# A change to a kernel

A Trainium2 kernel in raw Bass. Each change is traced through the code before it is run; then its result is given, and at the end why.

## The inputs

From the reference program:

~~~python
D_MODEL = 1024
BATCH = 1
SEQ = 1024
DEPTH = 1
DEC_BATCH = 8
DEC_SEQ = 8
PAST_LEN = 8192
PAGE_SIZE = 128
D_MIX = D_MODEL
W_A = D_MIX // 2
W_B = D_MIX - W_A
H_A = 8
H_B = 8
HD_B = W_B // H_B
D_IN = 2 * W_A + 2 * W_B
D_FF = 4 * D_MODEL
CONV_A_WIDTH = 31
CONV_B_WIDTH = 4
RG_C = 8.0
EPS = 1e-6
kernel_name = "hymba_conformer_rglru_adaln_decoder_step"
_drawn_inputs = setup_inputs
def setup_inputs(seed: int = 0) -> dict:
    key = jax.random.key(seed)
    ks = jax.random.split(key, 40)
    f32 = jnp.float32
    def nrm(k, shape, scale):
        return jax.random.normal(k, shape, f32) * scale
    u = jax.random.uniform(ks[0], (DEPTH, W_B), f32, 0.9, 0.999)
    a_base = u ** (1.0 / RG_C)
    lru_lambda = jnp.log(a_base) - jnp.log1p(-a_base)
    return {
        "x_prompt": nrm(ks[1], (BATCH, SEQ, D_MODEL), 1.0),
        "x_sample": nrm(ks[2], (DEC_BATCH, DEC_SEQ, D_MODEL), 1.0),
        "c_prompt": nrm(ks[3], (BATCH, D_MODEL), 1.0),
        "c_sample": nrm(ks[4], (DEC_BATCH, D_MODEL), 1.0),
        "state_conv_a": nrm(ks[5], (DEPTH, DEC_BATCH, CONV_A_WIDTH - 1, W_A), 1.0),
        "state_conv_b": nrm(ks[6], (DEPTH, DEC_BATCH, CONV_B_WIDTH - 1, W_B), 1.0),
        "state_lru_h": nrm(ks[7], (DEPTH, DEC_BATCH, W_B), 0.5),
        "w_ada": nrm(ks[8], (DEPTH, D_MODEL, 6 * D_MODEL), D_MODEL ** -0.5),
        "b_ada": nrm(ks[9], (DEPTH, 6 * D_MODEL), 0.02),
        "g_mix": 1.0 + nrm(ks[10], (DEPTH, D_MODEL), 0.02),
        "w_in": nrm(ks[11], (DEPTH, D_MODEL, D_IN), D_MODEL ** -0.5),
        "b_in": nrm(ks[12], (DEPTH, D_IN), 0.02),
        "conv_a_w": nrm(ks[13], (DEPTH, CONV_A_WIDTH, W_A), CONV_A_WIDTH ** -0.5),
        "conv_a_b": nrm(ks[14], (DEPTH, W_A), 0.02),
        "ln_a_g": 1.0 + nrm(ks[15], (DEPTH, W_A), 0.02),
        "ln_a_b": nrm(ks[16], (DEPTH, W_A), 0.02),
        "conv_b_w": nrm(ks[17], (DEPTH, CONV_B_WIDTH, W_B), CONV_B_WIDTH ** -0.5),
        "conv_b_b": nrm(ks[18], (DEPTH, W_B), 0.02),
        "w_gate_a": nrm(ks[19], (DEPTH, H_B, HD_B, HD_B), HD_B ** -0.5),
        "b_gate_a": nrm(ks[20], (DEPTH, W_B), 0.02),
        "w_gate_x": nrm(ks[21], (DEPTH, H_B, HD_B, HD_B), HD_B ** -0.5),
        "b_gate_x": nrm(ks[22], (DEPTH, W_B), 0.02),
        "lru_lambda": lru_lambda,
        "w_out": nrm(ks[23], (DEPTH, D_MIX, D_MODEL), D_MIX ** -0.5),
        "g_ffn": 1.0 + nrm(ks[24], (DEPTH, D_MODEL), 0.02),
        "w_up": nrm(ks[25], (DEPTH, D_MODEL, D_FF), D_MODEL ** -0.5),
        "w_down": nrm(ks[26], (DEPTH, D_FF, D_MODEL), D_FF ** -0.5),
        "g_final": 1.0 + nrm(ks[27], (D_MODEL,), 0.02),
    }
def setup_inputs(seed=0):
    import zlib
    import numpy as np
    out = dict(_drawn_inputs(seed))
    spreads = {}
    factors = {'g_mix': 2.956,
     'conv_a_b': 8.0,
     'ln_a_g': 22.406,
     'ln_a_b': 23.601,
     'b_gate_a': 8.0,
     'b_gate_x': 8.0,
     'g_ffn': 3.649,
     'g_final': 9.787}
    for name, (base, spread) in spreads.items():
        noise = np.random.default_rng([zlib.crc32(name.encode()), seed]).standard_normal(out[name].shape)
        drawn = base * np.exp(spread * noise) if base else spread * noise
        out[name] = __import__('jax').numpy.asarray(drawn.astype(out[name].dtype))
    for name, factor in factors.items():
        out[name] = (out[name] * factor).astype(out[name].dtype)
    return out
~~~

## The kernel

This version passes the check below. Parts that the changes do not touch are left out, as marked.

~~~python
from contextlib import ExitStack
import concourse.bass as bass
from concourse import mybir
F32 = mybir.dt.float32
F32R = mybir.dt.float32r
ALU = mybir.AluOpType
ACT = mybir.ActivationFunctionType
AX = mybir.AxisListType
P = 128
D = 1024
KD = D // P
SEQ = 1024
NB, TB = 8, 8
SMP = NB * TB
TOK = SEQ + SMP
NT = SEQ // P + 1
WA = 512
J = WA // P
KA, KB = 31, 4
# ... lines 20 to 23 left out
NC = 3
CW = [CH, CH, TOK - 2 * CH]
PROMPT2 = SEQ - 2 * CH
GA_P = KA - 1 + SEQ
GA_S = KA - 1 + TB
GA_W = GA_P + NB * GA_S
RB_P = KB - 1 + SEQ
RB_S = KB - 1 + TB
RB_W = RB_P + NB * RB_S
STEPS_A = KA + 2
EPS = 1e-6
N_ROWS_PAR = 15
C_BIN, C_BADA, C_GMIX, C_GFFN, C_CAB, C_LNG, C_LNB, C_CBB, C_BGA, C_BGX, C_LAM, C_CBW = (
    0, 16, 64, 72, 80, 84, 88, 92, 96, 100, 104, 108)
N_PAR = C_CBW + KB * J
M_SHM, M_SCM, M_GTM, M_SHF, M_SCF, M_GTF = (8 * i for i in range(6))
# ... lines 40 to 46 stand in the diff
def trunk(nc, x_prompt, x_sample, c_prompt, c_sample, state_conv_a, state_conv_b, state_lru_h,
          w_ada, b_ada, g_mix, w_in, b_in, conv_a_w, conv_a_b, ln_a_g, ln_a_b, conv_b_w, conv_b_b,
          w_gate_a, b_gate_a, w_gate_x, b_gate_x, lru_lambda, w_out, g_ffn, w_up, w_down, g_final,
          y_prompt, y_sample, ca_prompt, cb_prompt, h_prompt, ca_sample, cb_sample, h_sample):
    ctx = ExitStack()
    with ctx:
# ... lines 53 to 65 left out
        def sem(name):
            return ctx.enter_context(nc.semaphore(name))
        ident = sb("ident", [P, P])
        mean_w = sb("mean_w", [P, P])
        par = sb("par", [P, N_PAR])
# ... lines 71 to 74 left out
        pick = sb("pick", [P, 9])
# ... lines 76 to 79 left out
        hb = sb("hb", [P, 2, J])
        k4 = sb("k4", [P, 2, J])
        sp = sb("sp", [P, 5, J])
# ... lines 83 to 85 left out
        raw = sb("raw", [P, 2, D])
# ... lines 87 to 91 left out
        w_hi = sb("w_hi", [P, 2, D], F32R)
        w_lo = sb("w_lo", [P, 2, D], F32R)
        stk = sb("stk", [P, KD, P], F32R)
        rx = shared([("conv_a_below", [P, J, TOK], F32), ("smp_prod", [P, 2, SMP, KA], F32)],
                    [("conv_a", [P, J, TOK], F32), ("gel", [P, J, TOK], F32)],
                    [("x2", [P, NT, D], F32)])
        conv_a, smp_prod, gel, x2 = rx["conv_a"], rx["smp_prod"], rx["gel"], rx["x2"]
        rh = shared([("ada0", [P, ADA0, KD, GW], F32)],
                    [("act_hi", [P, KD, TOK], F32R), ("act_lo", [P, KD, TOK], F32R)])
        ada0, act_hi, act_lo = rh["ada0"], rh["act_hi"], rh["act_lo"]
        rw = shared([("ld_sa", [120, 2, WA], F32), ("ld_c", [9, 2, D], F32),
                     ("ld_par", [P, 3, P], F32), ("ld_sb", [NB * (KB - 1), WA], F32)],
# ... lines 104 to 109 stand in the diff
        lru, ga, rec, sg, wb_hi, wb_lo = (rw[n] for n in ("lru", "ga", "rec", "sg", "wb_hi", "wb_lo"))
# ... lines 111 to 116 stand in the diff
        rt = shared([("sq", [P, J, CH], F32)], [("relu", [P, 2, CH], F32), ("relu2", [P, 2, CH], F32)],
                    [("stage", [P, 4, WA], F32)], [("raw_ada", [P, 2, 2 * GW], F32)], [("xn", [P, 2, D], F32)])
        raw_ada = rt["raw_ada"]
        sq, relu, relu2, stage, xn = rt["sq"], rt["relu"], rt["relu2"], rt["stage"], rt["xn"]
        ps = ctx.enter_context(nc.psum_tensor("ps", [P, 8, 512], F32))
        c_in, par_in, sa_in, wg_in = (sem(n) for n in ("c_in", "par_in", "sa_in", "wg_in"))
        x_in = [sem(f"x_in{t}") for t in range(NT)]
        ada0_in = [[sem(f"ada0_in{g}_{h}") for h in range(2)] for g in range(ADA0)]
        raw_in = [sem("raw_in0"), sem("raw_in1")]
        gf_in, stored = sem("gf_in"), sem("stored")
        ada_in = [sem("ada_in0"), sem("ada_in1")]
        staged_out = sem("staged_out")
        pool_set = sem("pool_set")
        pool_ord = sem("pool_ord")
# ... lines 131 to 137 stand in the diff
        std_done, xn_done = sem("std_done"), sem("xn_done")
        tr_done, hf_d, hf_a = sem("tr_done"), sem("hf_d"), sem("hf_a")
        nhi_done, nlo_done = sem("nhi_done"), sem("nlo_done")
        nlo_even, nlo_odd = sem("nlo_even"), sem("nlo_odd")
        sc_done = sem("sc_done")
        hi_ready, lo_ready = sem("hi_ready"), sem("lo_ready")
        strip_a, strip_b = sem("strip_a"), sem("strip_b")
        evac_a, evac_b = sem("evac_a"), sem("evac_b")
        ga_ready, conva_tap, convb_tap = sem("ga_ready"), sem("conva_tap"), sem("convb_tap")
        smp_ready, smp_sum = sem("smp_ready"), sem("smp_sum")
        gated, tails = sem("gated"), sem("tails")
        st_tr, st_cp = sem("st_tr"), sem("st_cp")
        gate_a, gate_x = sem("gate_a"), sem("gate_x")
        a_done, th_done, q_done, m_done, h_done, yb_done = (
            sem(n) for n in ("a_done", "th_done", "q_done", "m_done", "h_done", "yb_done"))
        k_done = sem("k_done")
        mean_done, xc_done, sq_done, var_done, sd_done, xs_done, sig_done, ya_done = (
            sem(n) for n in ("mean_done", "xc_done", "sq_done", "var_done", "sd_done", "xs_done",
# ... lines 156 to 173 left out
        rows = [P] * (NT - 1) + [SMP]
        a_t = [lru[:, j, :] for j in range(J)]
        m_t = [rec[:, j, 0:TOK] for j in range(J)]
        def wait(eng, s, value):
            if not isinstance(value, int) or value > 0:
                eng.wait_ge(s, value)
        def wait_apart(eng, s, value):
            eng.wait_ge(pool_set, 1)
            eng.wait_ge(s, value)
# ... lines 183 to 188 stand in the diff
        def _(sp):
            def load_x(t):
                src = x_prompt[0, t * P:(t + 1) * P, :] if t < NT - 1 else xs_rows
                sp.dma_start(x2[0:rows[t], t, :], src).then_inc(x_in[t], 16)
            def load_piece(n_ge, slot, src, view):
                wait(sp, lo_ready, n_ge)
                dst = raw_k[:, slot, :, :] if view else raw[:, slot, :]
                sp.dma_start(dst, src).then_inc(raw_in[slot], 16)
            def load_ada(m, i):
                wait(sp, ada_lo, 4 * m + i - 1)
                sp.dma_start(raw_ada[:, i % 2, :].rearrange("p (k n) -> p k n", n=GW),
                             wada_v[:, 2 * i:2 * i + 2, bass.ds(m * GW + ADA0 * GW, GW)]).then_inc(ada_in[i % 2], 16)
            sp.wait_ge(c_in, 32)
            for g in range(ADA0):
                for h in range(2):
                    sp.dma_start(ada0[:, g, 4 * h:4 * h + 4, :],
                                 wada_v[:, 4 * h:4 * h + 4, g * GW:(g + 1) * GW]).then_inc(ada0_in[g][h], 16)
# ... lines 206 to 215 left out
            def step(m, nxt, apart=WA):
                if nxt is not None:
                    for s in range(2):
                        load_piece(2 * m + s + 1, s, win_v[:, :, bass.ds(nxt + s * apart, P)], True)
                load_ada(m, 2)
                load_ada(m, 3)
                if nxt is not None:
                    load_ada(m + 1, 0)
                    load_ada(m + 1, 1)
# ... lines 225 to 263 left out
        def _(pool):
# ... lines 265 to 307 left out
            def step(m, glu, first, last):
                if not last:
                    strip_lo(2 * m + 2, 0, strip_a, NC * (m + 1))
                split_ada(4 * m + 2, 0)
                split_ada(4 * m + 3, 1)
                if glu and first:
                    product(m)
                    pool.wait_ge(sa_cp, 2)
                    pool.wait_ge(tr_done, NT)
                if not last:
                    strip_lo(2 * m + 3, 1, strip_b, NC * (m + 1))
                    split_ada(4 * m + 4, 0)
                if glu and not first:
                    product(m)
                if not last:
                    split_ada(4 * m + 5, 1)
                if glu:
                    sample_taps(m, m % 2)
# ... lines 326 to 373 left out
        def _(act):
            ordered = [0]
            def own(ins):
                ordered[0] += 1
                ins.then_inc(act_ord, 1)
                act.wait_ge(act_ord, ordered[0])
# ... lines 380 to 401 left out
            def norm(n, t, src, junk, wait_free):
                wait_free()
                r = rows[t]
                own(act.activation(junk[0:r, 0:D], src[0:r, t, :], ACT.Square, accum_out=ssq[0:r, 0, t:t + 1]))
                act.activation(ssq[0:r, 1, t:t + 1], ssq[0:r, 0, t:t + 1], ACT.Sqrt, scale=1.0 / D,
                               bias=eps[0:r, :]).then_inc(std_done, 1)
# ... lines 408 to 423 left out
            def strip_hi(n, slot, used, count):
                wait(act, used, count)
                hi(n, slot, w_hi[:, slot, :], 16 * (n // 2 + 1))
            def group_rows(g, bank):
                act.activation(ada_rows[:, :], ps[:, bank, :], ACT.Copy).then_inc(rows_out, 1)
            def group_out(g, bank, col):
                act.wait_ge(ada_tr, g + 1)
                for i in range(4):
                    last = act.activation(mod[:, bass.ds(4 * g + i, 1), :], ps[:, bank, col + 9 * i:col + 9 * i + 9].unsqueeze(1),
                                          ACT.Identity, bias=par[:, bass.ds(C_BADA + i + 4 * g, 1)])
                last.then_inc(ada_evac, 1)
            def ada_split(m, i):
                q, slot = 4 * m + i, i % 2
                wait_apart(act, ada_in[slot], 16 * (2 * m + i // 2 + 1))
                wait(act, ada_used, q - 1)
                act.activation(aw_hi[:, slot, :], raw_ada[:, slot, :],
                               ACT.Copy).then_inc(ada_hi, 1)
# ... lines 441 to 477 stand in the diff
                else:
                    act.activation(dst_p(c * CH, PROMPT2), ps[:, src_bank, 0:PROMPT2], func, bias=bias)
                    act.activation(dst_s, ps[:, src_bank, PROMPT2:PROMPT2 + SMP].rearrange("p (b t) -> p b t", t=TB),
                                   func, bias=bias).then_inc(done, 1)
            def value_out(c, bank, j):
                chunk_out(c, bank, lambda o, w: ga[:, j, KA - 1 + o:KA - 1 + o + w], ga_s[:, j, :, KA - 1:GA_S],
                          ACT.Identity, par[:, bass.ds(C_BIN + j, 1)], evac_a)
            def gate_out(c, bank, j):
                chunk_out(c, bank, lambda o, w: sg[:, o:o + w], sg[:, SEQ:TOK].rearrange("p (b t) -> p b t", t=TB),
                          ACT.Sigmoid, par[:, bass.ds(C_BIN + J + j, 1)], evac_b)
# ... lines 488 to 490 left out
            def gelu_out(c, bank, j, done):
                chunk_out(c, bank, lambda o, w: gel[:, j, o:o + w],
                          gel[:, j, SEQ:TOK].rearrange("p (b t) -> p b t", t=TB), ACT.Gelu_apprx_tanh,
                          par[:, bass.ds(C_BIN + 3 * J + j, 1)], done)
            def step(m, first, last, out_a, out_b):
                if not first:
                    wait_apart(act, ada_used, 4 * m)
                    group_rows(m + ADA0 - 1, 6)
                for c in range(NC):
                    if c == 2 and not first:
# ... lines 501 to 507 stand in the diff
                ada_split(m, 2)
                ada_split(m, 3)
                for c in range(NC):
                    wait_apart(act, strip_b, NC * m + c + 1)
                    out_b(c, (c + 1) % 2)
                if not last:
                    act.wait_ge(raw_in[1], 16 * (m + 2))
                    act.activation(w_hi[:, 1, :], raw[:, 1, :], ACT.Copy).then_inc(hi_ready, 1)
# ... lines 516 to 527 stand in the diff
            def gelu_step(q, last):
                def out_a(c, bank):
                    if q == 0 and c == 0:
                        act.wait_ge(smp_sum, J)
# ... lines 532 to 540 stand in the diff
            gelu_step(1, True)
            act.wait_ge(ada_used, 4 * 2 * J)
            group_rows(ADA_G - 1, 6)
            act.wait_ge(ada_tr, ADA_G)
            group_out(ADA_G - 1, 7, 0)
            act.wait_ge(k_done, 3 + 8)
            act.wait_ge(strip_b, NC * 2 * J)
            act.wait_ge(ada_used, 4 * 2 * J)
# ... lines 549 to 656 left out
            def mlp(b, last):
                n = W_MLP0 + 2 + 8 * b
                half = W_MLP0 // 2 + 1 + 4 * b
                def down(i, at, slot):
                    hi(n, slot, wb_hi[:, i, :], 16 * (half + at // 2 + 1))
                def strip(at, slot, count):
                    wait(act, up_done, count)
                    hi(n, slot, w_hi[:, slot, :], 16 * (half + at // 2 + 1))
# ... lines 665 to 705 left out
        def _(dve):
            ordered = [0]
            def own(ins):
                ordered[0] += 1
                ins.then_inc(dve_ord, 1)
                dve.wait_ge(dve_ord, ordered[0])
# ... lines 712 to 741 left out
            def modulate(n, t, scale, shift0, slot, free, lo_sem, slot_lo=None, free_lo=0):
# ... lines 743 to 747 left out
                if t < NT - 1:
# ... lines 749 to 751 left out
                    last.then_inc(hf_d, 1)
                    if lo_sem is not None:
                        dve.wait_ge(hf_a, hfa(n))
                else:
                    hs = hf[:, :, 0:SMP].rearrange("p k (b t) -> p k b t", t=TB)
                    src = ps[:, b:b + 2, :].rearrange("p a (k c) -> p (a k) c", c=P)[:, :, 0:SMP].rearrange(
# ... lines 758 to 762 left out
                    for k in range(KD):
                        last = dve.tensor_tensor(hs[:, k], hs[:, k],
                                                 mod[:, shift0 + k, 1:9].unsqueeze(2).broadcast_to([P, NB, TB]), ALU.add)
                    last.then_inc(hf_d, 1)
                if lo_sem is not None:
                    dve.wait_ge(nhi_done, n + 1)
# ... lines 769 to 798 stand in the diff
                    w = taps(k)
                    win, win_s = src[:, j, k:k + SEQ], src_s[:, j, :, k:k + TB]
                    if k == 0:
                        bias = par[:, bass.ds(bias_col + j, 1)]
                        dve.tensor_scalar(out[:, j, 0:SEQ], win, w, bias, ALU.mult, ALU.add).then_inc(done, 1)
                        dve.tensor_scalar(out_s, win_s, w, bias, ALU.mult, ALU.add).then_inc(done, 1)
                    else:
                        dve.wait_ge(done, 2 * width * j + 2 * k - 1 + base)
                        dve.scalar_tensor_tensor(out=out[:, j, 0:SEQ], in0=win, scalar=w, in1=out[:, j, 0:SEQ],
                                                 op0=ALU.mult, op1=ALU.add).then_inc(done, 1)
                        dve.wait_ge(done, 2 * width * j + 2 * k + base)
                        dve.scalar_tensor_tensor(out=out_s, in0=win_s, scalar=w, in1=out_s,
                                                 op0=ALU.mult, op1=ALU.add).then_inc(done, 1)
            acc = [ps[:, 2 + 2 * n:4 + 2 * n, :].rearrange("p a b -> p (a b)") for n in range(2)]
            def conv_a_tile(j):
                out, out_s, bias = conv_a[:, j, 0:SEQ], conv_a[:, j, SEQ:TOK], par[:, bass.ds(C_CAB + j, 1)]
                for k in range(KA):
                    w, win, a = caw[:, bass.ds(j + k * J, 1)], ga[:, j, k:k + SEQ], acc[k % 2]
                    if k == 0:
                        dve.tensor_scalar(a, win, w, bias, ALU.mult, ALU.add).then_inc(conva_tap, 1)
                    elif k == 1:
                        dve.tensor_scalar(a, win, w, None, ALU.mult).then_inc(conva_tap, 1)
                    else:
                        if k == KA // 4:
                            dve.wait_ge(smp_ready, j + 1)
                            dve.tensor_reduce(out_s, smp_prod[:, j % 2, :, :], AX.X, ALU.add).then_inc(smp_sum, 1)
                        dve.wait_ge(conva_tap, STEPS_A * j + k - 1)
                        dve.scalar_tensor_tensor(out=out if k == KA - 1 else a, in0=win, scalar=w, in1=a,
                                                 op0=ALU.mult, op1=ALU.add).then_inc(conva_tap, 1)
                dve.wait_ge(conva_tap, STEPS_A * j + KA)
                dve.tensor_tensor(out, out, acc[1], ALU.add).then_inc(conva_tap, 1)
                dve.wait_ge(smp_sum, j + 1)
# ... lines 831 to 839 stand in the diff
                    dve.wait_ge(out, NC * (J + 1) + NC * q)
                    j = 2 * q + s
                    conv(rec, rec_s, KB, lambda k: par[:, bass.ds(C_CBW + j + k * J, 1)], cb, j, convb_tap, C_CBB, 0)
            def over_tiles(ap, w):
                return ap.unsqueeze(1).broadcast_to([P, J, w])
            for c in range(NC):
                t0, w = c * CH, CW[c]
                dve.wait_ge(mean_done, c + 1)
                dve.tensor_tensor(conv_a[:, :, t0:t0 + w], conv_a[:, :, t0:t0 + w], over_tiles(ps[:, 2 + c, 0:w], w),
                                  ALU.subtract).then_inc(xc_done, 1)
# ... lines 850 to 889 left out
            def ya_lo(c):
# ... lines 891 to 893 left out
                ins = dve.tensor_tensor(act_lo[:, 0:J, t0:t0 + n], conv_a[:, :, t0:t0 + n],
                                        act_hi[:, 0:J, t0:t0 + n].bitcast(F32), ALU.subtract)
                if c == 2:
                    ins = dve.tensor_tensor(stk[:, 0:J, SMP:P], conv_a[:, :, SEQ:TOK],
# ... lines 898 to 925 left out
            def add_tile(t, bank, first):
                src = ps[:, bank:bank + 2, :].rearrange("p a b -> p (a b)")
# ... lines 928 to 951 left out
            def squares(b):
                for q in range(12):
# ... lines 954 to 961 left out
                    ins = dve.tensor_tensor(wb_lo[:, FI + i, cols], f[:, 0:n], wb_hi[:, FI + i, cols].bitcast(F32),
                                            ALU.subtract)
                    if c == 2:
                        ins = dve.tensor_tensor(stk[:, i, SMP:P], f[:, PROMPT2:CW[c]], stk[:, i, 0:SMP].bitcast(F32),
# ... lines 966 to 980 left out
            def final(t):
# ... lines 982 to 984 left out
                dve.scalar_tensor_tensor(out=x2[0:r, t, :], in0=x2[0:r, t, :], scalar=ssq[0:r, 2, t:t + 1],
                                         in1=raw[0:r, 0, :], op0=ALU.mult, op1=ALU.mult).then_inc(fin_y, 1)
# ... lines 987 to 991 left out
        def _(pe):
            mm = nc.tensor.matmul
            pe.wait_ge(pool_set, 1)
            pe.wait_ge(c_in, 32)
            for k in range(KD):
                last = nc.tensor.transpose(ps[:, 0, 9 * k:9 * k + 9], ld_c[0:9, 0, k * P:(k + 1) * P], ident[0:9, 0:9])
            last.then_inc(c_tr, 1)
            def ada_plain(g):
                for h in range(2):
                    pe.wait_ge(ada0_in[g][h], 16)
# ... lines 1002 to 1009 stand in the diff
            nc.tensor.transpose(ps[:, 1, 256:288], ld_par[0:32, 2, :], ident[0:32, 0:32])
            for j in range(J):
                last = nc.tensor.transpose(ps[:, 1, 288 + 24 * j:312 + 24 * j], ld_sb[:, j * P:(j + 1) * P],
                                           ident[0:24, 0:24])
            last.then_inc(par_tr, 1)
            pe.wait_ge(sa_in, 32)
            for h in range(2):
                for j in range(J):
# ... lines 1018 to 1060 stand in the diff
                    xh, xl = act_hi[:, k, c * CH:c * CH + CW[c]], act_lo[:, k, c * CH:c * CH + CW[c]]
                    out = ps[:, bank, 0:CW[c]]
                    mm(out, wh, xh, start=(k == 0), stop=False)
                    mm(out, wh, xl, start=False, stop=False)
                    last = mm(out, wl, xh, start=False, stop=(k == KD - 1))
                last.then_inc(done, 1)
            def mean(c, bank, src, done):
                for j in range(J):
                    last = mm(ps[:, bank, 0:CW[c]], mean_w[:, :], src(j), start=(j == 0), stop=(j == J - 1))
                last.then_inc(done, 1)
            def mean_a(c):
                if c == 0:
                    pe.wait_ge(conva_tap, STEPS_A * J)
                mean(c, 2 + c, lambda j: conv_a[:, j, c * CH:c * CH + CW[c]], mean_done)
            def var_a(c):
# ... lines 1076 to 1124 stand in the diff
            for j in range(J):
                pe.wait_ge(convb_tap, 2 * KB * (j + 1))
                for g, done, out in ((0, gate_a, evac_a), (1, gate_x, evac_b)):
                    for c in range(NC):
                        if j > 0:
                            pe.wait_ge(out, NC * (2 * J + j) - 2 + c)
                        mm(ps[:, 3 * g + c, 0:CW[c]], wg[:, g, j, :], cb[:, j, c * CH:c * CH + CW[c]],
                           start=True, stop=True).then_inc(done, 1)
            def turn_state(n, bank, r, src):
                wait(pe, st_cp, n - 1)
# ... lines 1135 to 1206 left out
            def mlp(b, first):
                n = W_MLP0 + 8 * b
                for i in range(FI):
                    at = (0, 1, 4, 7)[i]
# ... lines 1211 to 1245 left out
def hfa(n):
    return n + 1 - (n >= NT - 1) - (n >= 2 * NT - 1)
# ... lines 1248 to 1268 left out
~~~

## The check

Each version is built for the chip and then run in the instruction-level simulator with its race detector on. The run must end, and the outputs must be finite and agree with the reference within bounds. A version can fail by a data race, a semaphore race, a deadlock, NaN or inf, wrong values, a read of memory that it has not written, or a refusal by the build. The simulator fills memory that was never written with NaN and refuses most reads of bytes that still belong to an earlier tile. The race detector takes semaphore waits and drains, with what follows from them, as order. Queue order serves between TensorE's matmuls and transposes, except in the row-tile case below; on another engine it does not order a compute instruction's write after an earlier compute instruction's read, whatever the distance. It also counts as data races, when nothing orders them, two engines on one PSUM bank and 32-partition quadrant, reads included; two matmuls from different row tiles of one tiling mode into one bank and quadrant; and two Pool instructions in which different Q7 cores both read or both write the same 16 partitions, the cores being counted from each operand's start partition. A wait on an engine's compute instruction covers its earlier compute instructions. Most reads of SBUF or PSUM bytes last written under another tensor's name are refused, padding included.

## Change 1, to the kernel above

~~~diff
--- before.py
+++ after.py
@@ -40,7 +40,7 @@
 GW = 512
 ADA0 = 4
 ADA_G = 6 * D // GW
-AHEAD = 4
+ADA_PLAIN = 2
 C_LO = 32
 W_OUT0 = 16
 W_MLP0 = W_OUT0 + KD
@@ -104,6 +104,7 @@
                     [("lru", [P, J, TOK], F32), ("ga", [P, J, GA_W], F32), ("rec", [P, J, RB_W], F32),
                      ("sg", [P, TOK], F32), ("ada_rows", [P, GW], F32),
                      ("tail_p", [P, J, KA - 1], F32)],
+                    [("above_h", [P, J, TOK], F32), ("ada_h", [P, J, GA_W], F32R), ("ada_l", [P, J, RB_W], F32R)],
                     [("aw_hi", [P, 2, D], F32R), ("aw_lo", [P, 2, D], F32R)],
                     [("wb_hi", [P, KD, D], F32R), ("wb_lo", [P, KD, D], F32R)])
         ld_sa, ld_c, ld_par, ld_sb = (rw[n] for n in ("ld_sa", "ld_c", "ld_par", "ld_sb"))
@@ -111,6 +112,7 @@
         tail_p = rw["tail_p"]
         cb = ga[:, :, 0:TOK]
         ada_rows, aw_hi, aw_lo = rw["ada_rows"], rw["aw_hi"], rw["aw_lo"]
+        ada_h, ada_l = rw["ada_h"][:, :, KA - 1:KA - 1 + D], rw["ada_l"][:, :, KB - 1:KB - 1 + D]
         rg = shared([("gt_p", [P, D], F32), ("gt_s", [SMP, D], F32)],
                     [("wg", [P, 2, J, P], F32), ("rstd", [P, TOK], F32)])
         wg, rstd, gt_p, gt_s = rg["wg"], rg["rstd"], rg["gt_p"], rg["gt_s"]
@@ -131,7 +133,7 @@
         act_ord, dve_ord = sem("act_ord"), sem("dve_ord")
         c_sig, c_silu, c_tr, c_cp = sem("c_sig"), sem("c_silu"), sem("c_tr"), sem("c_cp")
         par_tr, par_cp, sa_tr, sa_cp = sem("par_tr"), sem("par_cp"), sem("sa_tr"), sem("sa_cp")
-        ada0_used = sem("ada0_used")
+        ada0_used, ada0_hi, ada0_lo, ada0_free = (sem(n) for n in ("ada0_used", "ada0_hi", "ada0_lo", "ada0_free"))
         ada_hi, ada_lo, ada_used = sem("ada_hi"), sem("ada_lo"), sem("ada_used")
         rows_out, ada_tr, ada_evac = sem("rows_out"), sem("ada_tr"), sem("ada_evac")
         c_zero = sem("c_zero")
@@ -183,6 +185,8 @@
         def up_bank(i, c):
             return 3 * (i % 2) + (c + 2) % NC
         def bank_pair(n):
+            if n < NT:
+                return (4, 2, 6)[n % 3]
             return 4 if n % 2 == 0 else 6
         block = ctx.enter_context(nc.Block())
         @block.sync
@@ -441,37 +445,45 @@
             def rows9(g):
                 act.wait_ge(ada0_used, g + 1)
                 act.activation(ada_rows[0:9, :], ps[0:9, 6 + g % 2, :], ACT.Copy).then_inc(rows_out, 1)
+            def ada0_high(e):
+                g, i = ADA_PLAIN + e // 4, e % 4
+                act.wait_ge(ada0_in[g][i // 2], 16)
+                wait(act, ada0_free, e - 3)
+                act.activation(ada_h[:, e % 4, :], ada0[:, g, 2 * i:2 * i + 2, :].rearrange("p a b -> p (a b)"),
+                               ACT.Copy).then_inc(ada0_hi, 1)
+            def norm_x(t):
+                norm(t, t, x2, sg, lambda: act.wait_ge(x_in[t], 16))
             act.wait_ge(pool_set, 3)
-            for g in range(ADA0):
-                for t in ((0,), (1, 2), (3, 4), (5, 6))[g]:
-                    norm(t, t, x2, sg, lambda: act.wait_ge(x_in[t], 16))
-                rows9(g)
-                if g == 0:
-                    act.wait_ge(par_cp, 1)
-                if g == ADA0 - 1:
-                    for s in range(2):
-                        strip_hi(s, s, strip_a, 0)
-                group_out(g, 0, P + 36 * g)
-            for t in range(7, NT):
-                norm(t, t, x2, sg, lambda: act.wait_ge(x_in[t], 16))
+            norm_x(0)
+            norm_x(1)
+            for e in range(4):
+                ada0_high(e)
+            norm_x(2)
+            rows9(0)
+            norm_x(3)
+            act.wait_ge(par_cp, 1)
+            group_out(0, 0, P)
+            norm_x(4)
+            rows9(1)
+            for e in range(4, 8):
+                ada0_high(e)
+                if e < 6:
+                    norm_x(e + 1)
+            group_out(1, 0, P + 36)
+            act.wait_ge(ada0_free, 4)
+            group_rows(2, 6)
+            norm_x(7)
+            act.wait_ge(ada0_free, 8)
+            group_out(2, 0, P + 72)
+            group_rows(3, 7)
+            norm_x(8)
+            group_out(3, 0, P + 108)
+            for s in range(2):
+                strip_hi(s, s, strip_a, 0)
             act.wait_ge(sc_done, 1)
-            for t in range(NT):
-                if t == NT - 1:
-                    act.wait_ge(pool_set, 5)
-                    for g, w in ((0, w_gate_a), (1, w_gate_x)):
-                        for half in range(2):
-                            at = slice(64 * half, 64 * half + 64)
-                            act.dma_start(wg[at, g, :, at],
-                                          w[0].rearrange("(j h) i o -> h i j o", h=2)[half]).then_inc(wg_in, 16)
+            act.wait_ge(sa_tr, 2)
+            def modulate_x(t):
                 modulate(t, t, sc_m, M_SHM, t % 2, nlo_odd if t % 2 else nlo_even, t // 2)
-            lam = par[:, C_LAM:C_LAM + J]
-            own(act.activation(sp[:, 0, :], lam, ACT.Abs))
-            act.activation(sp[:, 1, :], sp[:, 0, :], ACT.Exp, scale=-1.0).then_inc(k_done, 1)
-            act.wait_ge(k_done, 2)
-            act.activation(sp[:, 3, :], sp[:, 2, :], ACT.Ln).then_inc(k_done, 1)
-            act.wait_ge(sa_tr, 2)
-            ada_split(0, 0)
-            ada_split(0, 1)
             def chunk_out(c, src_bank, dst_p, dst_s, func, bias, done):
                 if c < 2:
                     act.activation(dst_p(c * CH, CH), ps[:, src_bank, 0:CH], func, bias=bias).then_inc(done, 1)
@@ -501,7 +513,7 @@
                         wait_apart(act, ada_tr, m + ADA0)
                         group_out(m + ADA0 - 1, 7, 0)
                     wait_apart(act, strip_a, NC * m + c + 1)
-                    out_a(c, 2 if first and c == 2 else c % 2)
+                    out_a(c, c % 2)
                 if not last:
                     act.wait_ge(raw_in[0], 16 * (m + 2))
                     act.activation(w_hi[:, 0, :], raw[:, 0, :], ACT.Copy).then_inc(hi_ready, 1)
@@ -516,12 +528,44 @@
                 if not last:
                     ada_split(m + 1, 0)
                     ada_split(m + 1, 1)
-            def glu_step(j, first):
+            def glu_step(j):
                 def out_b(c, bank):
                     if c == 0:
                         act.wait_ge(ga_ready, 2 * j + 1)
                     gate_out(c, bank, j)
-                step(j, first, False, lambda c, bank: value_out(c, bank, j), out_b)
+                step(j, False, False, lambda c, bank: value_out(c, bank, j), out_b)
+            def first_out(c):
+                act.wait_ge(strip_a, c + 1)
+                value_out(c, 0, 0)
+                act.wait_ge(strip_b, c + 1)
+                gate_out(c, 1, 0)
+            for t in range(6):
+                modulate_x(t)
+            act.wait_ge(ga_ready, 1)
+            first_out(0)
+            modulate_x(6)
+            modulate_x(7)
+            first_out(1)
+            modulate_x(8)
+            act.wait_ge(pool_set, 5)
+            for g, w in ((0, w_gate_a), (1, w_gate_x)):
+                for half in range(2):
+                    at = slice(64 * half, 64 * half + 64)
+                    act.dma_start(wg[at, g, :, at], w[0].rearrange("(j h) i o -> h i j o", h=2)[half]).then_inc(wg_in, 16)
+            first_out(2)
+            ada_split(0, 0)
+            ada_split(0, 1)
+            for s in range(2):
+                act.wait_ge(raw_in[s], 32)
+                act.activation(w_hi[:, s, :], raw[:, s, :], ACT.Copy).then_inc(hi_ready, 1)
+                if s == 0:
+                    ada_split(0, 2)
+                    ada_split(0, 3)
+            ada_split(1, 0)
+            ada_split(1, 1)
+            lam = par[:, C_LAM:C_LAM + J]
+            own(act.activation(sp[:, 0, :], lam, ACT.Abs))
+            act.activation(sp[:, 1, :], sp[:, 0, :], ACT.Exp, scale=-1.0).then_inc(k_done, 1)
             def rec_step(q):
                 step(q + J, False, False, lambda c, bank: rec_out(c, bank, 2 * q, evac_a),
                      lambda c, bank: rec_out(c, bank, 2 * q + 1, evac_b))
@@ -532,9 +576,10 @@
                     gelu_out(c, bank, 2 * q, evac_a)
                 step(q + J + J // 2, False, last, out_a,
                      lambda c, bank: gelu_out(c, bank, 2 * q + 1, evac_b))
-            glu_step(0, True)
             with act.Fori(1, J) as j:
-                glu_step(j, False)
+                glu_step(j)
+            act.wait_ge(k_done, 2)
+            act.activation(sp[:, 3, :], sp[:, 2, :], ACT.Ln).then_inc(k_done, 1)
             with act.Fori(0, J // 2) as q:
                 rec_step(q)
             gelu_step(0, False)
@@ -769,30 +814,32 @@
                     cols = slice(t * P, t * P + rows[t])
                     dve.tensor_tensor(act_lo[:, :, cols], hf[:, :, 0:rows[t]], act_hi[:, :, cols].bitcast(F32),
                                       ALU.subtract).then_inc(lo_sem, 1)
-            for t in range(NT):
+            def ada0_low(e):
+                g, i = ADA_PLAIN + e // 4, e % 4
+                dve.wait_ge(ada0_hi, e + 1)
+                dve.tensor_tensor(ada_l[:, e % 4, :], ada0[:, g, 2 * i:2 * i + 2, :].rearrange("p a b -> p (a b)"),
+                                  ada_h[:, e % 4, :].bitcast(F32), ALU.subtract).then_inc(ada0_lo, 1)
+            def scale_x(t):
                 scale_rows(t, t, x2, x2[0:rows[t], t, :])
+            scale_x(0)
+            scale_x(1)
+            for e in range(4):
+                ada0_low(e)
+            for t in range(2, 5):
+                scale_x(t)
+            for e in range(4, 8):
+                dve.wait_ge(ada0_free, e - 3)
+                ada0_low(e)
+                if e < 6:
+                    scale_x(e + 1)
+            scale_x(7)
+            scale_x(8)
             dve.wait_ge(ada_evac, ADA0)
             scales(sc_m, M_SCM, C_GMIX)
             dve.wait_ge(sc_done, 1)
             for t in range(NT):
                 modulate(t, t, sc_m, M_SHM, t % 2, t - 1, None if t % 2 else nlo_even, nlo_odd if t % 2 else nlo_even,
                          t // 2)
-            dve.wait_ge(par_cp, 1)
-            dve.wait_ge(k_done, 1)
-            e_, u_, ln_, w_ = (sp[:, n, :] for n in (1, 2, 3, 4))
-            dve.tensor_scalar(u_, e_, 1.0, None, ALU.add).then_inc(k_done, 1)
-            dve.wait_ge(k_done, 3)
-            own(dve.tensor_scalar(w_, u_, -1.0, None, ALU.add))
-            own(dve.tensor_tensor(e_, e_, w_, ALU.subtract))
-            own(dve.reciprocal(w_, u_))
-            own(dve.tensor_tensor(e_, e_, w_, ALU.mult))
-            own(dve.tensor_tensor(ln_, ln_, e_, ALU.add))
-            own(dve.tensor_scalar(w_, par[:, C_LAM:C_LAM + J], -1.0, 0.0, ALU.mult, ALU.max))
-            own(dve.tensor_tensor(ln_, ln_, w_, ALU.add))
-            dve.tensor_scalar(k4[:, 0, :], ln_, 4.0, None, ALU.mult).then_inc(k_done, 2)
-            dve.tensor_scalar(k4[:, 1, :], ln_, -4.0, None, ALU.mult).then_inc(k_done, 2)
-            dve.tensor_scalar(hb[:, 0, :], par[:, C_BGA:C_BGA + J], 0.5, None, ALU.mult).then_inc(k_done, 2)
-            dve.tensor_scalar(hb[:, 1, :], par[:, C_BGX:C_BGX + J], 0.5, None, ALU.mult).then_inc(k_done, 2)
             def conv(src, src_s, width, taps, out, j, done, bias_col, base):
                 out_s = out[:, j, SEQ:TOK].rearrange("p (b t) -> p b t", t=TB)
                 for k in range(width):
@@ -831,9 +878,27 @@
                 dve.tensor_scalar(out_s, out_s, bias, None, ALU.add).then_inc(conva_tap, 1)
                 dve.wait_ge(conva_tap, STEPS_A * (j + 1))
             dve.wait_ge(sa_cp, 2)
-            with dve.Fori(0, J) as j:
+            dve.wait_ge(ga_ready, 3)
+            conv_a_tile(0)
+            dve.wait_ge(par_cp, 1)
+            dve.wait_ge(k_done, 1)
+            e_, u_, ln_, w_ = (sp[:, n, :] for n in (1, 2, 3, 4))
+            dve.tensor_scalar(u_, e_, 1.0, None, ALU.add).then_inc(k_done, 1)
+            with dve.Fori(1, J) as j:
                 dve.wait_ge(ga_ready, 2 * j + 3)
                 conv_a_tile(j)
+            dve.wait_ge(k_done, 3)
+            own(dve.tensor_scalar(w_, u_, -1.0, None, ALU.add))
+            own(dve.tensor_tensor(e_, e_, w_, ALU.subtract))
+            own(dve.reciprocal(w_, u_))
+            own(dve.tensor_tensor(e_, e_, w_, ALU.mult))
+            own(dve.tensor_tensor(ln_, ln_, e_, ALU.add))
+            own(dve.tensor_scalar(w_, par[:, C_LAM:C_LAM + J], -1.0, 0.0, ALU.mult, ALU.max))
+            own(dve.tensor_tensor(ln_, ln_, w_, ALU.add))
+            dve.tensor_scalar(k4[:, 0, :], ln_, 4.0, None, ALU.mult).then_inc(k_done, 2)
+            dve.tensor_scalar(k4[:, 1, :], ln_, -4.0, None, ALU.mult).then_inc(k_done, 2)
+            dve.tensor_scalar(hb[:, 0, :], par[:, C_BGA:C_BGA + J], 0.5, None, ALU.mult).then_inc(k_done, 2)
+            dve.tensor_scalar(hb[:, 1, :], par[:, C_BGX:C_BGX + J], 0.5, None, ALU.mult).then_inc(k_done, 2)
             dve.wait_ge(tails, 1)
             with dve.Fori(0, J // 2) as q:
                 for s, out in ((0, evac_a), (1, evac_b)):
@@ -1002,8 +1067,51 @@
                     for k in range(4 * h, 4 * h + 4):
                         last = mm(ps[0:9, 6 + g % 2, :], c_t[:, k, :], ada0[:, g, k, :], start=(k == 0), stop=(k == KD - 1))
                 last.then_inc(ada0_used, 1)
+            def ada(i, bank, wh, wl, used):
+                for h in range(2):
+                    c = stk[:, 2 * i + h, :]
+                    mm(ps[:, bank, :], c, wh[:, h * GW:(h + 1) * GW], start=(i == 0 and h == 0), stop=False)
+                    last = mm(ps[:, bank, :], c, wl[:, h * GW:(h + 1) * GW], start=False, stop=(i == 3 and h == 1))
+                last.then_inc(used, 1)
+            def group_turn(g, bank, col):
+                pe.wait_ge(rows_out, g + 1)
+                for i in range(4):
+                    last = mm(ps[:, bank, col + 9 * i:col + 9 * i + 9], ada_rows[:, i * P:(i + 1) * P], pick[:, :],
+                              start=True, stop=True)
+                last.then_inc(ada_tr, 1)
+            def turn(n, t, src):
+                pe.wait_ge(xn_done, n + 1)
+                if n < NT:
+                    wait(pe, hf_d, n - 2)
+                    if n >= 3:
+                        pe.wait_ge(hf_a, hfa(n - 3))
+                else:
+                    pe.wait_ge(hf_d, n - 1)
+                    pe.wait_ge(hf_a, hfa(n - 2))
+                b, r = bank_pair(n), rows[t]
+                for k in range(KD):
+                    last = nc.tensor.transpose(ps[:, b + k // 4, (k % 4) * P:(k % 4) * P + r],
+                                               src[0:r, k * P:(k + 1) * P], ident[0:r, 0:r])
+                last.then_inc(tr_done, 1)
+            def turn9(g):
+                pe.wait_ge(rows_out, g + 1)
+                for i in range(4):
+                    at = P + 36 * g + 9 * i
+                    last = mm(ps[:, 0, at:at + 9], ada_rows[0:9, i * P:(i + 1) * P], ident[0:9, 0:9], start=True, stop=True)
+                last.then_inc(ada_tr, 1)
+            def ada_parts(e):
+                pe.wait_ge(ada0_hi, e + 1)
+                pe.wait_ge(ada0_lo, e + 1)
+                ada(e % 4, 6 + e // 4, ada_h[:, e % 4, :], ada_l[:, e % 4, :], ada0_free)
+            def group_turn0(g):
+                pe.wait_ge(rows_out, g + 1)
+                for i in range(4):
+                    at = P + 36 * g + 9 * i
+                    last = mm(ps[:, 0, at:at + 9], ada_rows[:, i * P:(i + 1) * P], pick[:, :], start=True, stop=True)
+                last.then_inc(ada_tr, 1)
             pe.wait_ge(c_silu, 1)
             ada_plain(0)
+            ada_plain(1)
             pe.wait_ge(par_in, 16 * N_ROWS_PAR)
             nc.tensor.transpose(ps[:, 1, 0:N_PAR], ld_par[0:N_PAR, 0, :], ident[0:N_PAR, 0:N_PAR])
             nc.tensor.transpose(ps[:, 1, P:P + KA * J], ld_par[0:KA * J, 1, :], ident[0:KA * J, 0:KA * J])
@@ -1018,43 +1126,21 @@
                     last = nc.tensor.transpose(ps[:, 2 + h, 120 * j:120 * j + 120], ld_sa[:, h, j * P:(j + 1) * P],
                                                ident[0:120, 0:120])
                 last.then_inc(sa_tr, 1)
-            def ada(i, bank, wh, wl, used):
-                for h in range(2):
-                    c = stk[:, 2 * i + h, :]
-                    mm(ps[:, bank, :], c, wh[:, h * GW:(h + 1) * GW], start=(i == 0 and h == 0), stop=False)
-                    last = mm(ps[:, bank, :], c, wl[:, h * GW:(h + 1) * GW], start=False, stop=(i == 3 and h == 1))
-                last.then_inc(used, 1)
-            def group_turn(g, bank, col):
-                pe.wait_ge(rows_out, g + 1)
-                for i in range(4):
-                    last = mm(ps[:, bank, col + 9 * i:col + 9 * i + 9], ada_rows[:, i * P:(i + 1) * P], pick[:, :],
-                              start=True, stop=True)
-                last.then_inc(ada_tr, 1)
-            def turn(n, t, src):
-                pe.wait_ge(xn_done, n + 1)
-                if n >= 2:
-                    pe.wait_ge(hf_d, n - 1)
-                    pe.wait_ge(hf_a, hfa(n - 2))
-                b, r = bank_pair(n), rows[t]
-                for k in range(KD):
-                    last = nc.tensor.transpose(ps[:, b + k // 4, (k % 4) * P:(k % 4) * P + r],
-                                               src[0:r, k * P:(k + 1) * P], ident[0:r, 0:r])
-                last.then_inc(tr_done, 1)
-            def turn9(g):
-                pe.wait_ge(rows_out, g + 1)
-                for i in range(4):
-                    at = P + 36 * g + 9 * i
-                    last = mm(ps[:, 0, at:at + 9], ada_rows[0:9, i * P:(i + 1) * P], ident[0:9, 0:9], start=True, stop=True)
-                last.then_inc(ada_tr, 1)
-            for g in range(1, ADA0):
-                if g >= 2:
-                    pe.wait_ge(rows_out, g - 1)
-                ada_plain(g)
-                turn9(g - 1)
-            turn(0, 0, x2[:, 0, :])
-            turn9(ADA0 - 1)
             pe.wait_ge(c_cp, 2)
             pe.wait_ge(c_zero, 2)
+            turn9(0)
+            for e in range(8):
+                if e % 4 == 0:
+                    pe.wait_ge(rows_out, 1 + e // 4)
+                ada_parts(e)
+                if e == 2:
+                    turn9(1)
+                if e == 4:
+                    turn(0, 0, x2[:, 0, :])
+                if e == 6:
+                    group_turn0(2)
+            turn(1, 1, x2[:, 1, :])
+            group_turn0(3)
             def strip(slot, bank, c, done):
                 for k in range(KD):
                     wh, wl = w_hi[:, slot, k * P:(k + 1) * P], w_lo[:, slot, k * P:(k + 1) * P]
@@ -1076,49 +1162,53 @@
                 pe.wait_ge(sq_done, c + 1)
                 wait(pe, sd_done, c)
                 mean(c, 7, lambda j: sq[:, j, 0:CW[c]], var_done)
-            def step(m, first, last=False):
+            def step(m, last=False):
                 for s, done in ((0, strip_a), (1, strip_b)):
-                    if first and s == 0:
-                        for t in (1, 2, 3, 4):
-                            turn(t, t, x2[:, t, :])
                     pe.wait_ge(hi_ready, 2 * m + s + 1)
                     pe.wait_ge(lo_ready, 2 * m + s + 1)
                     for c in range(NC):
-                        if first and s == 0:
-                            for t in ((), (5, 6, 7), (8,))[c]:
-                                turn(t, t, x2[:, t, :])
-                            pe.wait_ge(nhi_done, min(3 * c + 3, NT))
-                            pe.wait_ge(nlo_even, (2, 3, 5)[c])
-                            pe.wait_ge(nlo_odd, (1, 3, 4)[c])
                         out, count = ((evac_b, NC * m - 1), (evac_b, NC * m), (evac_a, NC * m + 1),
                                       (evac_a, NC * m + 2), (evac_a, NC * m + 3), (evac_b, NC * m + 1))[3 * s + c]
-                        if first and s == 0:
-                            strip(0, c, c, done)
-                        else:
-                            wait(pe, out, count)
-                            strip(s, (s + c) % 2, c, done)
-                        if c == 0 and s == 0 and not first:
+                        wait(pe, out, count)
+                        strip(s, (s + c) % 2, c, done)
+                        if c == 0 and s == 0:
                             group_turn(m + ADA0 - 1, 7, 0)
-                        if first:
-                            pieces = () if s == 0 else ((0,), (1,), (2, 3))[c]
-                        else:
-                            pieces = ((), (2 * s,), (2 * s + 1,))[c]
-                        for i in pieces:
-                            pe.wait_ge(ada_hi, 4 * m + i + 1)
-                            pe.wait_ge(ada_lo, 4 * m + i + 1)
-                            if i == 0 and first:
-                                pe.wait_ge(hf_d, NT)
-                                pe.wait_ge(hf_a, hfa(NT - 1))
-                            ada(i, 6, aw_hi[:, i % 2, :], aw_lo[:, i % 2, :], ada_used)
+                        for i in ((), (2 * s,), (2 * s + 1,))[c]:
+                            ada_piece(m, i)
                         if last and s == 1:
                             mean_a(c)
+            def ada_piece(m, i):
+                pe.wait_ge(ada_hi, 4 * m + i + 1)
+                pe.wait_ge(ada_lo, 4 * m + i + 1)
+                ada(i, 6, aw_hi[:, i % 2, :], aw_lo[:, i % 2, :], ada_used)
+            def first_step():
+                for t in range(2, 6):
+                    turn(t, t, x2[:, t, :])
+                for c in range(NC):
+                    for t in ((), (6, 7), (8,))[c]:
+                        turn(t, t, x2[:, t, :])
+                    pe.wait_ge(nhi_done, min(3 * c + 3, NT))
+                    pe.wait_ge(nlo_even, (2, 3, 5)[c])
+                    pe.wait_ge(nlo_odd, (1, 3, 4)[c])
+                    for s, done, out in ((0, strip_a, evac_a), (1, strip_b, evac_b)):
+                        if c == 0:
+                            pe.wait_ge(hi_ready, s + 1)
+                            pe.wait_ge(lo_ready, s + 1)
+                        else:
+                            pe.wait_ge(out, c)
+                        strip(s, s, c, done)
+                pe.wait_ge(hf_d, NT)
+                pe.wait_ge(hf_a, hfa(NT - 1))
+                for i in range(4):
+                    ada_piece(0, i)
+                pe.wait_ge(evac_a, NC)
             pe.wait_ge(par_cp, 4)
             pe.wait_ge(sa_cp, 2)
             pe.wait_ge(ada_evac, ADA0)
-            step(0, True)
+            first_step()
             with pe.Fori(1, 2 * J - 1) as m:
-                step(m, False)
-            step(2 * J - 1, False, True)
+                step(m)
+            step(2 * J - 1, True)
             group_turn(ADA_G - 1, 7, 0)
             pe.wait_ge(wg_in, 64)
             pe.wait_ge(xc_done, NC)
~~~

### Trace

1. The diff, hunk by hunk.
   - Constants: `AHEAD` goes, `ADA_PLAIN = 2` comes.
   - rw region: new group `above_h`, `ada_h`, `ada_l`, with the sliced views `ada_h` (columns 30..1054) and `ada_l` (columns 3..1027).
   - Semaphores `ada0_hi`, `ada0_lo`, `ada0_free`; `bank_pair` becomes (4,2,6) for n < 9.
   - ACT: prologue reordered, `ada0_high`, modulates split around `first_out`, gate DMAs and Ln moved, `glu_step(0)` unrolled.
   - DVE: `ada0_low` among the scales; softplus chain moved around the conv loop.
   - PE: groups 2 and 3 through hi/lo parts, `turn` with a three-deep ring, `first_step`, `step` without `first`.

2. Do the new tensors lie where intended? `above_h` has the shape of `lru`, `ada_h` that of `ga` (4 x 1358), `ada_l` that of `rec` (4 x 1115). With members laid out in order, each sits on its twin. The load group is 1024+2048+384+512 = 3968 words and `aw_hi`+`aw_lo` are 4096, both under lru's 4352, so neither touches `ada_h`. The views skip the pads (0..30 and 0..3) and the sample states (from 1054 and 1027), so early state copies survive. The bytes used return to `ga` by `value_out` at KA-1+o, and `rec_out` should do the same for `rec`; its body is left out. Growth is nil.

3. Operands. `ada_h` is written by ACT and `ada_l` by DVE as F32R, and both meet F32R `stk` in `ada`. Piece i holds k = 2i, 2i+1 with column halves h, which matches `stk[:, 2 * i + h, :]`. `start` falls at e%4 = 0 and `stop` at e%4 = 3. `stk` is guarded by `pe.wait_ge(c_cp, 2)` and `pe.wait_ge(c_zero, 2)`, now ahead of `turn9(0)`.

4. Slot reuse. At e=4 ACT waits `ada0_free` 1 and DVE waits 1; at e=7 both wait 4. PE posts `ada0_free` after waiting hi and lo e+1, so DVE's read of `ada_h` is covered too. `ada_h` is free for `value_out` because ACT waits `ada0_free` 8 long before it.

5. Prologue progress. PE: plain 0, plain 1, parameter and state transposes, `turn9(0)`. ACT: norms 0 and 1, high 0..3, norm 2, `rows9(0)`, norm 3, `group_out(0)` on ada_tr 1, norm 4, `rows9(1)`, high 4 on free 1. PE e=2 then needs rows_out 2, already posted without any need of e=3. DVE's scale 4 needs norm 4, which needs only ada_tr 1. `group_turn0(2)` after e=6 needs rows_out 3; ACT gets there with ada_tr 2 and free 4. Then e=7 gives free 8, `group_out(2)`, `group_rows(3, 7)`, rows_out 4. No cycle.

6. Does bank 0, 6 or 7 collide? `turn9(1)` writes bank 0 only after rows_out 2, which follows `group_out(0)` on ACT; rows_out 3 follows `group_out(1)`, and rows_out 4 follows `group_out(2)`. Strips start after ada_evac 4. Bank 6 is rewritten at e=0 after rows_out 1, bank 7 at e=4 after rows_out 2, and `turn(2)` takes banks 6,7 after rows_out 4. Each `ada_rows` overwrite follows a `group_out` that waited for the previous turn.

7. `turn(1)` now writes banks 2,3, where the state transposes sat, and it runs before `pe.wait_ge(sa_cp, 2)`. Is the copy out ordered? The copy lines are left out, but the Trainium skill on PSUM allows only ACT or DVE to read there, beside TensorE's writes. The printed ACT body from `rows9` on and the printed DVE body from `ada0_low` to the conv loop hold no such copy, so it precedes `norm_x(0)` or `scale_x(0)`. `turn(1)` waits `xn_done` 2, which follows std_done and the earlier work of both engines. Covered on this reading.

8. The ring: turn 3 reuses banks 4,5 of turn 0 with hf_d 1 and hf_a 1; turn 8 (banks 6,7) waits 6 and 6, covering tile 5. `ada_piece(0, 0)` into bank 6 waits hf_d 9 and hf_a 8. `conv_a_tile(0)` takes banks 2..5 after ga_ready 3, behind the ACT modulates of tiles 6 and 7.

9. `first_step`: strips use bank 0 (a) and bank 1 (b); c>0 waits evac c. Chunk 0 needs tiles 0..2, chunk 1 tiles 3..5, which ACT's six modulates cover before `first_out(0)`. Turns 6 and 7 need hf counts 4 and 5, turn 8 needs 6, all from tiles up to 5. ACT then supplies tiles 6..8 before `first_out(2)`. In step 1, c=0 on bank 0 is covered by `pe.wait_ge(evac_a, NC)`, c=1 by evac_b 3, c=2 by evac_a 4. A middle trip, m=2, c=0, waits evac_b 5, the last user of bank 0.

10. Weights for step 1: ACT rewrites `w_hi` after `first_out(2)` waited strip_a 3 and strip_b 3. `raw_in` 32 needs lo_ready 1 and 2, both given. Pool's order is strip_lo(2) (hi_ready 3), splits 2 and 3, product, strip_lo(3) (hi_ready 4), splits 4 and 5. ACT's order is hi 3, pieces 2 and 3, hi 4, pieces 4 and 5. Piece 2 waits ada_used 1, which PE reaches after the strips. Piece (1,0) waits ada_used 3 and a load gated by ada_lo 3; (1,1) waits 4. No cycle.

11. Could `act.wait_ge(ga_ready, 1)`, now before `ada_split(0, 0)`, hang? The first increment of `ga_ready` is left out. If it stood behind Pool's split of piece 0 there would be a cycle; no printed line puts it there. The odd-tile lows must already precede that split, since ACT's old modulates preceded it. This stays open.

12. Softplus: Exp makes k_done 1, DVE's add makes 2, Ln waits 2 and makes 3, DVE waits 3, then adds 8 to reach 11. DVE's wait for 1 comes after conv tile 0, whose samples need pieces (1,0) and (1,1); ACT does those just before Exp, with no return dependency. Ln follows the glu loop, which does not wait for `k4`. `own` counts stay in program order, and no printed Fori body contains one.

13. act_hi/act_lo lie over `ada0`. ACT's first modulate follows ada0_free 8, DVE's follows ada_evac 4, so all readers of `ada0` are finished. `sg` as norm scratch is written before `gate_out` on ACT with `own` waits. The `sa_tr` wait before `aw_hi` overwrites the loads is kept.

14. Weighing: no printed line yields a fault. The riskiest new access is `turn(1)` into banks 2,3, closed by `pe.wait_ge(xn_done, n + 1)`. The remaining doubt is the hidden `ga_ready` increment and hidden users of `AHEAD`. The forecast is a pass.

Verdict before the run: it passes the check (chance of passing: 77 in 100).

### Result

The version passed the check. It also gave the right result on a Trainium2 chip.

## Why change 1 passed

A near version deadlocked:

~~~text
DeadlockException: Deadlock detected!
simulate(): machine quiescent with 38 timeline(s) still parked — deadlock:
  core 0 I-2267: parked on SemWait { wait: SyncWait { sync_type: semaphore, id: 151, ant_name: Some("std_done"), wait_mode: sem_ge_imm, wait_value: Some(8), wait_reg: None }, receive_overhead_ns: 7 }
  core 0 I-390: parked on SemWait { wait: SyncWait { sync_type: semaphore, id: 161, ant_name: Some("hi_ready"), wait_mode: sem_ge_imm, wait_value: Some(1), wait_reg: None }, receive_overhead_ns: 35 }
[cut]
~~~

From that version to this one:

~~~diff
--- before.py
+++ after.py
@@ -471,8 +471,8 @@
                     norm_x(e + 1)
             group_out(1, 0, P + 36)
-            act.wait_ge(ada0_used, 3)
+            act.wait_ge(ada0_free, 4)
             group_rows(2, 6)
             norm_x(7)
-            act.wait_ge(ada0_used, 4)
+            act.wait_ge(ada0_free, 8)
             group_out(2, 0, P + 72)
             group_rows(3, 7)
~~~

The weak place is the evacuation of groups 2 and 3 on ACT. `ada0_used` is incremented only in `ada_plain`, and PE now calls that only for groups 0 and 1, so the count ends at 2. Groups 2 and 3 go through `ada_parts`, which posts `ada0_free` once per piece: 4 after group 2, 8 after group 3. The passing lines `act.wait_ge(ada0_free, 4)` and `act.wait_ge(ada0_free, 8)` therefore name counts that PE reaches, and reaches only after the last matmul into bank 6 and bank 7.

The near version waited `act.wait_ge(ada0_used, 3)`, which nothing can meet. ACT stops before `group_rows(2, 6)`, so `norm_x(7)` never posts the eighth `std_done`, and `strip_hi`, further down, never posts `hi_ready`. The message shows both: one wait parked on `std_done` 8 and one on `hi_ready` 1. These are victims; ACT's own wait is likely among the cut lines. The deciding rule comes from the code: a wait must name a count that the remaining increments reach.

The wait for 4 closes no cycle, because pieces 0 to 3 need nothing from ACT after `ada0_high(3)` except `rows9(0)` and `rows9(1)`, with `group_out(0)` ahead of the latter in ACT's order, all issued earlier than the wait. The wait for 8 closes none either: pieces 4 to 7 need nothing from ACT later than `group_rows(2, 6)`, which `group_turn0(2)` waits for ahead of piece 7 and which ACT issues before that wait.

The trace in hindsight. Step 5 decided it: it runs PE and ACT through the eight pieces and reaches rows_out 3 with "free 4" and rows_out 4 after "free 8". It does not say that `ada0_used` now ends at 2, which is why those two waits had to change. Steps 7, 11 and parts of 2 rest on left-out lines: the copy out of banks 2 and 3, the first `ga_ready` increment, and the body of `rec_out`. The pass settles, for the simulator, that `ga_ready` 1 does not hang, that `turn(1)` meets no reported race, and that no hidden line needs `AHEAD`; the separate chip run gave the right result.

To carry over. When some groups are moved from one producer routine to another, recount the final value of the old routine's semaphore and check every remaining wait on it, then check that the new wait's count marks the last write into the bank being read.
